# A change to a kernel

A Trainium2 kernel in raw Bass. Each change is traced through the code before it is run; then its result is given, and at the end why.

## The inputs

From the reference program:

~~~python
D_MODEL = 1024
BATCH = 1
SEQ = 512
DEPTH = 2
NORM_EPS = 1e-6
ROPE_BASE = 10000.0
RW_HEADS = 4
RW_HEAD_DIM = 64
RW_DIM = RW_HEADS * RW_HEAD_DIM
RW_DECAY_RANK = 32
RW_A_RANK = 32
RW_V_RANK = 32
RW_GATE_RANK = 64
RW_GN_EPS = 64e-5
RW_IN = 3 * RW_DIM + RW_DECAY_RANK + RW_A_RANK + RW_GATE_RANK
RET_HEADS = 4
RET_HEAD_DIM = 64
RET_DIM = RET_HEADS * RET_HEAD_DIM
RET_CHUNK = 128
RET_IN = 4 * RET_DIM
MLA_HEADS = 8
MLA_NOPE = 64
MLA_ROPE = 32
MLA_V = 64
MLA_Q_RANK = 384
MLA_KV_RANK = 256
MLA_DIM = MLA_HEADS * MLA_V
MLA_IN = MLA_Q_RANK + MLA_KV_RANK + MLA_ROPE
ATTN_BLOCK = 128
IN_DIM = RW_IN + RET_IN + MLA_IN
MIX_DIM = RW_DIM + RET_DIM + MLA_DIM
D_FF = -(-(8 * D_MODEL) // (3 * 256)) * 256
N_EVEN = (DEPTH + 1) // 2
N_ODD = DEPTH // 2
RG_WIDTH = D_MODEL
RG_HEADS = 8
RG_HEAD_DIM = RG_WIDTH // RG_HEADS
RG_CONV = 4
RG_C = 8.0
RG_CONV_LEFT = 2
SC_WIDTH = D_MODEL
SC_CONV = 3
SC_CONV_LEFT = 1
EVEN_IN = 2 * RG_WIDTH + 4 * SC_WIDTH
GLA_HEADS = 4
def setup_inputs(seed=0):
    out = dict(first_inputs(seed))
    for name, value in second_inputs(seed + 1).items():
        if name != "x":
            out[name + "_2"] = value
    return out
def setup_inputs(seed=0):
    import zlib
    import numpy as np
    out = dict(_drawn_inputs(seed))
    spreads = {}
    factors = {'rw_gn_b': 3.125,
     'rw_v0': 28.192,
     'mla_q_norm': 3.71,
     'rg_gate_b_2': 8.0,
     'rw_v1': 6.404,
     'rw_v2': 6.641}
    for name, (base, spread) in spreads.items():
        noise = np.random.default_rng([zlib.crc32(name.encode()), seed]).standard_normal(out[name].shape)
        drawn = base * np.exp(spread * noise) if base else spread * noise
        out[name] = jnp.asarray(drawn.astype(out[name].dtype))
    for name, factor in factors.items():
        out[name] = (out[name] * factor).astype(out[name].dtype)
    return out
~~~

## The kernel

This version passes the check below. Parts that the changes do not touch are left out, as marked.

~~~python
from collections import deque
from contextlib import ExitStack
import numpy as np
import concourse.bass as bass
from concourse import mybir
ALU = mybir.AluOpType
ACT = mybir.ActivationFunctionType
F32 = mybir.dt.float32
F32R = mybir.dt.float32r
I32 = mybir.dt.int32
AX_X = mybir.AxisListType.X
P = 128
D = 1024
T = 512
NT = T // P
DT = D // P
# ... lines 17 to 36 left out
GLA_CHUNK = 64
# ... lines 38 to 170 left out
def pack_slabs(x):
# ... lines 172 to 213 left out
    for m in range(DT):
        xa, za, xb, gb, gc, zb = (n * D + m * P for n in range(6))
# ... lines 216 to 282 left out
def two_blocks(nc, x_in, pos_in, slabs_in, par_in, small_in, gates_in, con_in, gain_in, out):
    with ExitStack() as ctx:
# ... lines 285 to 318 left out
        def A(t, n=1):
            return arena[:, t:t + n, :]
# ... lines 321 to 495 left out
        def taken(key):
            _, who, count = book[key]
            return released[who], count
        block = ctx.enter_context(nc.Block())
        @block.tensor
        def _(pe):
# ... lines 502 to 570 left out
            def norm_sum(tag):
                pe.wait_ge(ones_loaded, 16)
                pe.wait_ge(squares_summed, cnt.next(squares_summed))
                gemm(("ss", tag), "act", rows, [cst("ones")], [A(51)[:, 0, :]])
# ... lines 575 to 949 left out
            def norm_sum_both():
                pe.wait_ge(squares_summed, cnt.next(squares_summed))
                gemm(("ss", "even"), "act", rows, [cst("ones")], [A(10)[:, 0, :]])
                gemm(("ss", "final"), "act", rows, [cst("ones")], [A(51)[:, 0, :]])
# ... lines 954 to 973 left out
            for m in range(DT):
                w = split_tiles(split_slab(f"even_out{m}"), 0, 2 * DT)
                split_gemm(("eo", m), "act", [w[k] for k in EVEN_ORDER], [mix[k] for k in EVEN_ORDER],
# ... lines 977 to 982 left out
            gemm(("ss", "even_post"), "act", rows, [cst("ones")] * 2, [A(51)[:, 0, :], A(50)[:, 0, :]], output_squares)
# ... lines 984 to 1005 left out
            def odd_norm_sum():
                pe.wait_ge(odd_squares_summed, 1)
                gemm(("ss", "odd"), "act", rows, [cst("ones")], [A(8)[:, 0, :]])
# ... lines 1009 to 1058 left out
            def gla_scores(hd):
                long, short = (group(("gs", hd, n), "dve") for n in range(2))
                early, late = slice(0, GLA_CHUNK), slice(GLA_CHUNK, P)
                for j in range(NT):
                    js = slice(j * P, (j + 1) * P)
                    ss = slice(j * GLA_CHUNK, (j + 1) * GLA_CHUNK)
# ... lines 1065 to 1068 left out
                    pe.matmul(short[early, ss], keys[1][:, early], queries[1][:, early], start=(j == 0), stop=(j == NT - 1))
                    mm = pe.matmul(short[late, ss], keys[0][:, late], queries[0][:, late], start=(j == 0), stop=(j == NT - 1))
# ... lines 1071 to 1171 left out
        def _(act):
# ... lines 1173 to 1178 left out
            def inverse_root(key, to, n, eps=0):
                act.wait_ge(psum_ready, finished(key))
                b = bank(key)
                f(to, b[:, :], ACT.Ln, bias=epsilon[:, eps:eps + 1], scale=1.0 / n).then_inc(cnt.up(act_done), 1)
                act.wait_ge(cnt.sem, cnt.value)
                f(to, to, ACT.Exp, scale=-0.5).then_inc(cnt.up(act_released), 1)
# ... lines 1185 to 1216 left out
            for l in range(DEPTH):
# ... lines 1218 to 1242 left out
                inverse_root(("ss", ("attn", l)), rstd[:, :], D)
# ... lines 1244 to 1255 left out
                inverse_root(("mqs", l), A(51)[:, 0, :], Q_RANK)
                inverse_root(("mkvs", l), A(52)[:, 0, :], KV_RANK)
# ... lines 1258 to 1348 left out
                for hp in range(2):
                    inverse_root(("rss", l, hp), A(hp)[:, 0, :], 64)
# ... lines 1351 to 1399 left out
                for hp in range(2):
                    inverse_root(("yvar", l, hp), A(51 + hp)[:, 0, :], RW_HD, 1)
# ... lines 1402 to 1411 left out
                inverse_root(("ss", ("ffn", l)), rstd[:, :], D)
# ... lines 1413 to 1429 left out
                        for m in range(DT):
                            prepare(f"down{l}_{m}_0")
                for m in range(DT):
                    prepare(f"down{l}_{m}_1")
                    act.wait_ge(*taken(("down", l, m, 1)))
                    if l == DEPTH - 1:
                        if m >= 2:
                            act.wait_ge(gained_used, cnt.next(gained_used))
                        f(A(8 + m % 2)[:, 0, :], h[:, m, :], ACT.Square, scale=pr("final_norm", m)).then_inc(cnt.up(act_done), 1)
                        square_and_high(m, both_gains[:, m:m + 1], HN_HIGHS[m])
                    else:
                        square_and_high(m, pr(f"attn_norm{l + 1}", m), HN_HIGHS[m])
                act.wait_ge(square_used, cnt.next(square_used))
            prepare("even_xa_za0")
            act.preload_act_table_set(ROOTS)
            inverse_root(("ss", "even"), rstd[:, :], D, 3)
            inverse_root(("ss", "final"), A(28)[:, 0, :], D)
            def recurrence(m):
                for d in range(2):
                    for g in range(2):
                        act.wait_ge(psum_ready, finished(("gate_ri", m, d, g)))
                        b = bank(("gate_ri", m, d, g))
                        if m and d == 0 and g == 0:
                            act.wait_ge(gated_ready, cnt.next(gated_ready))
                        f(A(26 + 2 * d + g)[:, 0, :], b[:, :], ACT.Sigmoid,
                                     bias=pr("gate_b", (d * 2 + g) * DT + m)).then_inc(cnt.up(act_released), 1)
                act.wait_ge(cnt.sem, cnt.value)
                if m == 0:
                    prepare("even_xa_za1")
                for d in range(2):
                    r = A(26 + 2 * d)[:, 0, :]
                    f(A(48 + d)[:, 0, :], r, ACT.Tanh, scale=splus[:, d * DT + m:d * DT + m + 1]).then_inc(cnt.up(act_done), 1)
                    f(rg_a(d), r, ACT.Exp, scale=sp_t[:, 1, d * DT + m:d * DT + m + 1]).then_inc(cnt.up(act_done), 1)
                act.wait_ge(cnt.sem, cnt.value)
                for d in range(2):
                    f(A(26 + 2 * d)[:, 0, :], rg_a(d), ACT.Square).then_inc(cnt.up(conv_padded), 1)
                for d in range(2):
                    act.wait_ge(sqrt_ready, cnt.next(sqrt_ready))
                    f(A(48 + d)[:, 0, :], A(48 + d)[:, 0, :], ACT.Sqrt).then_inc(cnt.up(ebuf_used), 1)
            def gate_silu(m):
                if m >= 2:
                    act.wait_ge(mix_even_ready, cnt.next(mix_even_ready))
                scaled_silu(("za", m), A(21 + m % 2)[:, 0, :])
            def mix_high(k):
                high(EVEN_HIGH[k], A(k)[:, 0, :])
            gate_silu(0)
            for m in range(DT):
                prepare(f"even_xb_gc{m}")
                recurrence(m)
                if m < DT - 1:
                    prepare(f"even_xa_za{m + 1}")
                    prepare(f"even_gb_zb{m}")
                    gate_silu(m + 1)
                    if m:
                        act.wait_ge(silu_used, cnt.next(silu_used))
                    scaled_silu(("zb", m), A(25)[:, 0, :])
            prepare(f"even_gb_zb{DT - 1}")
            act.wait_ge(silu_used, cnt.next(silu_used))
            act.wait_ge(gated_ready, cnt.next(gated_ready))
            for k in EVEN_ORDER[0:7]:
                mix_high(k)
            act.wait_ge(psum_ready, finished(("zb", DT - 1)))
            act.wait_ge(mix_even_ready, cnt.next(mix_even_ready, 2))
            for k in EVEN_ORDER[7:11]:
                mix_high(k)
            scaled_silu(("zb", DT - 1), A(25)[:, 0, :])
            for k in EVEN_ORDER[11:15]:
                mix_high(k)
            prepare("even_out0")
            act.wait_ge(silu_used, cnt.next(silu_used))
            mix_high(EVEN_ORDER[15])
            act.preload_act_table_set(ROOTS)
            def outputs(name, tag, slab_of, base):
                for m in range(DT):
                    prepare(slab_of(m))
                    if m == DT - 1:
                        act.wait_ge(square_used, cnt.next(square_used))
                        act.wait_ge(psum_ready, finished((name, m)))
                        f(A(49 + m % 2)[:, 0, :], bank((name, m))[:, :], ACT.Square).then_inc(cnt.up(last_square_ready), 1)
                        at = slab_index["odd_qk1"]
# ... lines 1510 to 1516 stand in the diff
                    if m >= 2:
# ... lines 1518 to 1523 stand in the diff
                f(R(HN_HIGHS[m]), h[:, m, :], ACT.Copy, scale=pr("odd_pre", m)).then_inc(cnt.up(high_ready), 1)
                f(A(m)[:, 0, :], h[:, m, :], ACT.Square).then_inc(cnt.up(residual_square_ready), 1)
            slot = slab_index["odd_qk1"] % SLOTS
            f(ring_high[:, slot, SECOND_HALF], ring[:, slot, SECOND_HALF], ACT.Copy).then_inc(cnt.up(slab_high_ready), 1)
            splits.append("odd_qk1")
            prepare("odd_qk2")
            inverse_root(("ss", "odd"), rstd[:, :], D)
            prepare("odd_qk3")
            prepare("odd_lr")
            def gla_logs(hd):
                for d in range(2):
                    act.wait_ge(psum_ready, finished(("gz", hd, d)))
                    z = gla_t(hd, d, 1)
                    f(z, bank(("gz", hd, d))[:, :], ACT.Abs).then_inc(cnt.up(act_done), 1)
                    act.wait_ge(cnt.sem, cnt.value)
                    f(z, z, ACT.Exp, scale=-1.0).then_inc(cnt.up(act_done), 1)
                    act.wait_ge(cnt.sem, cnt.value)
                    f(z, z, ACT.Ln, bias=1.0).then_inc(cnt.up(gla_log_ready), 1)
            def gla_exps(hd):
                for half in range(2):
                    act.wait_ge(psum_ready, finished(("gc", hd, half)))
                    for d in range(2):
                        cum = bank(("gc", hd, half))[:, d * 256:(d + 1) * 256].rearrange("p (j t) -> p j t", t=GLA_CHUNK)
                        end = GLA_CHUNK - 1 if d == 0 else 0
                        f(halves(gla_t(hd, d, 1))[:, :, half, :], cum, ACT.Exp, scale=1 / 16.0).then_inc(cnt.up(act_done), 1)
                        f(halves(gla_t(hd, d, 2))[:, :, half, :], cum, ACT.Exp, scale=-1 / 16.0).then_inc(cnt.up(act_done), 1)
                        filled = cnt.value
                        f(gla_dec[:, hd % 3, d, :].rearrange("p (j s) -> p j s", s=2)[:, :, half], cum[:, :, end],
                          ACT.Exp, scale=1 / 16.0).then_inc(cnt.up(act_released if d else act_done), 1)
                act.wait_ge(act_done, filled)
                for d in range(2):
                    middle = GLA_CHUNK - 1 if d == 0 else GLA_CHUNK
                    f(gla_pair(hd, d)[:, :, middle::P], cst("ones")[:, 0:2 * NT].rearrange("p (a j) -> p a j", a=2),
                      ACT.Copy).then_inc(cnt.up(gla_exps_ready), 1)
            for n in range(4):
                prepare(f"odd_v{n}")
                if 1 <= n <= 2:
                    gla_exps(n - 1)
                if n < 2:
                    gla_logs(n)
                if n == 0:
                    act.wait_ge(rstd_column_ready, cnt.next(rstd_column_ready))
                for jj in range(2):
                    act.wait_ge(psum_ready, finished(("gv", n, jj)))
                    b = bank(("gv", n, jj))
                    dst = A(8 + 4 * jj, 4).rearrange("p (i a) d -> p i (a d)", i=2)
                    for i in range(2):
                        ins = f(dst[:, i, n * 256:(n + 1) * 256], b[:, i * 256:(i + 1) * 256], ACT.Copy,
                                scale=rstd_token[:, 2 * jj + i:2 * jj + i + 1])
                        ins.then_inc(cnt.up(act_released if i else act_done), 1)
            for m in range(8):
                if m < 6:
                    prepare(f"odd_r{m // 2}")
                scaled_silu(("gr", m), A(16 + m)[:, 0, :])
            act.preload_act_table_set(ROOTS)
            def gla_kt(hd):
                for d in range(2):
                    copy_out(("gkt", hd, d), A(GLA_KT + d)[:, 0, :])
            def gla_out(hd):
                if hd >= 2:
                    act.wait_ge(gla_o_used, cnt.next(gla_o_used))
                for eh in range(2):
                    act.wait_ge(psum_ready, finished(("go", hd, eh)))
                    b = bank(("go", hd, eh))
                    f(gla_out_tile(hd, eh), b[:, :], ACT.Copy).then_inc(cnt.up(act_done), 1)
                    f(gla_square_tile(hd, eh), b[:, :], ACT.Square).then_inc(cnt.up(act_released), 1)
            def gla_inverse_root(hd):
                inverse_root(("gss", hd), gla_root_tile(hd), GLA_DV)
            def gla_highs(hd):
                act.wait_ge(gla_mix_ready, cnt.next(gla_mix_ready))
                for m in (2 * hd, 2 * hd + 1):
                    high(16 + m, A(gla_mix(m))[:, 0, :])
            def tokens(j):
                for n in range(2):
                    copy_out(("ht", j, n), token_h(j, n))
            gla_kt(0)
            gla_logs(2)
            tokens(0)
            gla_kt(1)
            gla_exps(2)
# ... lines 1604 to 1624 left out
            for n in range(2):
                for j in range(NT):
# ... lines 1627 to 1630 left out
                    if n == 0:
                        f(out_rstd[:, 0, j:j + 1], out_squares[:, j, 0:1], ACT.Identity, bias=epsilon[:, 0:1],
                          scale=1.0 / D).then_inc(cnt.up(act_done), 1)
                        if j == NT - 1:
                            prepare("odd_out1_0")
                    else:
                        f(out_rstd[:, 1, j:j + 1], out_squares[:, j, 1:2], ACT.Ln, bias=out_rstd[:, 0, j:j + 1],
                          scale=1.0 / D).then_inc(cnt.up(act_done), 1)
# ... lines 1639 to 1641 left out
        def _(dve):
# ... lines 1643 to 1758 left out
            for l in range(DEPTH):
# ... lines 1760 to 1803 left out
                dve.wait_ge(*taken(("ss", ("attn", l))))
# ... lines 1805 to 2054 left out
                dve.wait_ge(*taken(("ss", ("ffn", l))))
# ... lines 2056 to 2089 left out
            dve.wait_ge(*taken(("ss", "even")))
            rstd_squared = A(52)[:, 0, :]
            tt(rstd_squared, rstd[:, :], rstd[:, :], MUL).then_inc(cnt.up(dve_done), 1)
            dve.wait_ge(*taken(("ss", "final")))
# ... lines 2094 to 2116 left out
                    dve.wait_ge(cnt.sem, cnt.value)
                    step = slice(None) if d == 0 else slice(None, None, -1)
                    dve.tensor_tensor_scan(A(50 + d)[:, 0, step], rg_a(d)[:, step], i[:, step], 0.0,
                                                  MUL, ADD).then_inc(cnt.up(gated_ready if d else dve_done), 1)
                dve.wait_ge(gated_ready, m + 1)
                dve.wait_ge(cnt.sem, cnt.value)
                tt(A(50)[:, 0, :], A(50)[:, 0, :], A(51)[:, 0, :], ADD).then_inc(cnt.up(dve_done), 1)
                dve.wait_ge(cnt.sem, cnt.value)
                tt(A(m)[:, 0, :], A(50)[:, 0, :], A(21 + m % 2)[:, 0, :], MUL).then_inc(cnt.up(mix_even_ready), 1)
            def convolved(m):
                ua = A(19 + m % 2)[:, 0, :]
                scaled(("xa", m), xa[:, 2:2 + T])
                scale_bank(("za", m))
                dve.wait_ge(dve_released, taken(("xa", m))[1])
                ts(ua, xa[:, 0:T], pr("conv_w", m), pr("conv_b", m), MUL, ADD).then_inc(cnt.up(dve_done), 1)
                for k in range(1, 4):
                    dve.wait_ge(cnt.sem, cnt.value)
                    stt(ua, xa[:, k:k + T], pr("conv_w", k * DT + m), ua, MUL, ADD).then_inc(cnt.up(conv_ready if k == 3 else dve_done), 1)
            def short_conv_input(m):
                dve.wait_ge(psum_ready, finished(("xb", m)))
                tt(A(23)[:, 0, :], bank(("xb", m))[:, :], rstd_squared, MUL).then_inc(cnt.up(dve_released), 1)
            def short_conv(m):
                c = A(24)[:, 0, :]
                dve.wait_ge(psum_ready, finished(("gc", m)))
                b = bank(("gc", m))
                dve.wait_ge(*taken(("xb", m)))
                tt(xg[:, 1:1 + T], b[:, :], A(23)[:, 0, :], MUL).then_inc(cnt.up(dve_released), 1)
                dve.wait_ge(cnt.sem, cnt.value)
                ts(c, xg[:, 0:T], pr("sc_w", m), None, MUL).then_inc(cnt.up(dve_done), 1)
                for k in range(1, 3):
                    dve.wait_ge(cnt.sem, cnt.value)
                    stt(c, xg[:, k:k + T], pr("sc_w", k * DT + m), c, MUL, ADD).then_inc(cnt.up(dve_done), 1)
                dve.wait_ge(cnt.sem, cnt.value)
            def mix_low(k):
                low(k, A(k)[:, 0, :], EVEN_HIGH[k])
            convolved(0)
            for m in range(DT):
                c, yb = A(24)[:, 0, :], A(DT + m)[:, 0, :]
                prepare(f"even_xb_gc{m}")
                short_conv_input(m)
                if m:
                    gated_inputs(m)
                    short_conv(m)
                else:
                    short_conv(m)
                    gated_inputs(m)
                    prepare("even_xa_za1")
                gated(m)
                if m < DT - 1:
                    prepare(f"even_xa_za{m + 1}")
                    convolved(m + 1)
                prepare(f"even_gb_zb{m}")
                dve.wait_ge(psum_ready, finished(("gb", m)))
                b = bank(("gb", m))
                tt(yb, b[:, :], c, MUL).then_inc(cnt.up(dve_released), 1)
                last = m == DT - 1
                if last:
                    for k in EVEN_ORDER[0:7]:
                        mix_low(k)
                scale_bank(("zb", m))
                dve.wait_ge(*taken(("gb", m)))
                tt(yb, yb, rstd[:, :], MUL).then_inc(cnt.up(dve_done), 1)
                if last:
                    for k in EVEN_ORDER[7:11]:
                        mix_low(k)
                dve.wait_ge(cnt.sem, cnt.value)
                dve.wait_ge(*taken(("zb", m)))
                tt(yb, yb, A(25)[:, 0, :], MUL).then_inc(cnt.up(silu_used), 1)
            for k in EVEN_ORDER[11:15]:
                mix_low(k)
            prepare("even_out0")
            mix_low(EVEN_ORDER[15])
            def post_norm(tag, gain, signal, slab_of, base, pre=None):
                sum_squares(lambda m: prepare(slab_of(m)))
                slot = slab_index["odd_qk1"] % SLOTS
                dve.wait_ge(odd_half_high, 1)
                tt(ring_low[:, slot, FIRST_HALF], ring[:, slot, FIRST_HALF], ring_high[:, slot, FIRST_HALF].bitcast(F32),
                   SUB).then_inc(cnt.up(odd_half_split), 1)
                dve.wait_ge(*taken(("ss", tag)))
                gained = []
# ... lines 2197 to 2203 stand in the diff
                        dve.wait_ge(dve_done, gained[m - 1])
                        tt(h[:, m - 1, :], h[:, m - 1, :], A(base + m - 1)[:, 0, :], ADD).then_inc(cnt.up(signal), 1)
                    if pre and m >= 2:
                        gained_low(m - 2, pr(pre, m - 2), HN_LOWS[m - 2], HN_HIGHS[m - 2])
                dve.wait_ge(slab_high_ready, cnt.next(slab_high_ready))
                tt(ring_low[:, slot, SECOND_HALF], ring[:, slot, SECOND_HALF], ring_high[:, slot, SECOND_HALF].bitcast(F32),
                   SUB).then_inc(cnt.up(slab_split), 1)
                splits.append("odd_qk1")
            post_norm("even_post", "even_post", residual_ready, lambda m: f"even_out{m}", 16, "odd_pre")
            prepare("odd_qk2")
            dve.wait_ge(*taken(("ss", "odd")))
            cp(stat[:, 0, 0:1], stat[:, 1, 0:1]).then_inc(cnt.up(rstd_token_ready), 1)
            for m in range(8):
                dve.wait_ge(psum_ready, finished(("qk", m)))
                stt(A(m)[:, 0, :], bank(("qk", m))[:, :], P ** -0.5 if m < 4 else 1.0, rstd[:, :], MUL,
                    MUL).then_inc(cnt.up(dve_released), 1)
                prepare(f"odd_qk{m // 2}")
            prepare("odd_lr")
            dve.memset(A(24)[GATE_BIAS:GATE_BIAS + 1, 0, :], 1.0).then_inc(cnt.up(gate_ones_ready), 1)
            scaled("lr", A(24)[0:32, 0, :], slice(0, 32))
            norm_columns("odd")
            def gla_log_gates(hd):
                for d in range(2):
                    dve.wait_ge(gla_log_ready, cnt.next(gla_log_ready))
                    stt(gla_t(hd, d, 0), bank(("gz", hd, d))[:, :], 0.0, gla_t(hd, d, 1), MIN, SUB).then_inc(cnt.up(dve_released), 1)
            def gla_decayed(hd):
                for d in range(2):
                    dve.wait_ge(gla_exps_ready, cnt.next(gla_exps_ready))
                    kst, q, k = (gla_t(hd, d, i) for i in range(3))
                    dve.wait_ge(*taken(("qk", 7)))
                    if d == 0:
                        dec = gla_dec[:, hd % 3, :, :].rearrange("p d (j s) -> p d j s", s=2)
                        tt(gla_through[:, hd % 3, :, :], dec[:, :, :, 0], dec[:, :, :, 1], MUL).then_inc(cnt.up(dve_done), 1)
                    tt(k, k, A(4 + hd)[:, 0, :], MUL).then_inc(cnt.up(dve_done), 1)
                    tt(q, q, A(hd)[:, 0, :], MUL).then_inc(cnt.up(dve_done), 1)
                    dve.wait_ge(dve_done, cnt.value - 1)
                    to_end = gla_dec[:, hd % 3, d, 1 - d::2, None].broadcast_to((P, NT, P))
                    ch = lambda ap: ap.rearrange("p (j t) -> p j t", t=P)
                    tt(ch(kst), ch(k), to_end, MUL).then_inc(cnt.up(gla_inputs_ready if d else dve_done), 1)
            def gla_reads(hd):
                for d in range(2):
                    from_start = gla_dec[:, hd % 3, d, d::2, None].broadcast_to((P, NT, P))
                    ch = lambda ap: ap.rearrange("p (j t) -> p j t", t=P)
                    tt(ch(gla_read(hd, d)), ch(gla_t(hd, d, 1)), from_start, MUL).then_inc(cnt.up(gla_reads_ready if d else dve_done), 1)
            def gla_masked(hd):
                f4 = lambda ap: ap.rearrange("p (j t) -> p j t", t=P)
                pt = A(GLA_PT + hd % 2)[:, 0, :]
                within = (A(47)[:, 0, :] if hd == 3 else ring_tile(ring_high_plain, 6))[:, 0:256].rearrange(
                    "p (j t) -> p j t", t=GLA_CHUNK)
                if hd == 0:
                    dve.wait_ge(psum_ready, finished(("gr", 7)))
                for n in range(2):
                    dve.wait_ge(psum_ready, finished(("gs", hd, n)))
                tt(f4(pt), f4(bank(("gs", hd, 0))[:, :]), cst("gla_long")[:, None, :].broadcast_to((P, NT, P)),
                   MUL).then_inc(cnt.up(dve_released), 1)
                tt(within, bank(("gs", hd, 1))[:, 0:256].rearrange("p (j t) -> p j t", t=GLA_CHUNK),
                   cst("gla_short")[:, None, :].broadcast_to((P, NT, GLA_CHUNK)), MUL).then_inc(cnt.up(dve_released), 1)
                dve.wait_ge(cnt.sem, cnt.value)
                for half in range(2):
                    r = slice(GLA_CHUNK * half, GLA_CHUNK * (half + 1))
                    own = halves(pt)[r, :, half, :]
                    tt(own, own, within[r], ADD).then_inc(cnt.up(gla_pt_ready if half else dve_done), 1)
            def gla_states(hd):
                dve.wait_ge(psum_ready, finished(("gkv", hd, 0)))
                both = (flat(35, 3) if hd % 2 else ring_low_plain[:, OUT_SLOT, :])[:, 0:512]
                cp(both, bank(("gkv", hd, 0))[:, :]).then_inc(cnt.up(dve_released), 1)
                for step in range(1, NT - 1):
                    dve.wait_ge(psum_ready, finished(("gkv", hd, step)))
                    dve.wait_ge(cnt.sem, cnt.value)
                    b = bank(("gkv", hd, step))
                    for d in range(2):
                        j = step if d == 0 else NT - 1 - step
                        stt(gla_state(hd, d, step + 1), gla_state(hd, d, step), gla_through[:, hd % 3, d, j:j + 1],
                            b[:, d * 256:(d + 1) * 256], MUL, ADD).then_inc(cnt.up(dve_released if d else dve_done), 1)
            def gla_gated(hd):
                dve.wait_ge(*taken(("gss", hd)))
                for eh in range(2):
                    o = gla_out_tile(hd, eh)
                    stt(o, o, pr("gla_norm", eh), gla_root_tile(hd), MUL, MUL).then_inc(cnt.up(dve_done), 1)
                dve.wait_ge(cnt.sem, cnt.value)
# ... lines 2284 to 2452 left out
def kernel(**inputs):
# ... lines 2454 to 2456 left out
    arrays = {
# ... lines 2458 to 2464 left out
        "gain_in": np.ascontiguousarray(np.broadcast_to(x["odd_norm_post_2"][0], (P, D))),
# ... lines 2466 to 2468 left out
    out = nc.dram_tensor("out", (P, NT, D), F32, kind="ExternalOutput").ap()
# ... lines 2470 to 2472 left out
    return y.transpose(1, 0, 2).reshape(1, T, D)
~~~

## The check

Each version is built for the chip and then run in the instruction-level simulator with its race detector on. The run must end, and the outputs must be finite and agree with the reference within bounds. A version can fail by a data race, a semaphore race, a deadlock, NaN or inf, wrong values, a read of memory that it has not written, or a refusal by the build. The simulator fills memory that was never written with NaN and refuses most reads of bytes that still belong to an earlier tile.

## Change 1, to the kernel above

~~~diff
--- before.py
+++ after.py
@@ -1510,7 +1510,6 @@
                         act.wait_ge(slab_loaded[at % SLOTS], 16 * (at // SLOTS + 1))
                         f(ring_high[:, at % SLOTS, FIRST_HALF], ring[:, at % SLOTS, FIRST_HALF],
                           ACT.Copy).then_inc(cnt.up(odd_half_high), 1)
-                        inverse_root(("ss", tag), A(52)[:, 0, :], D)
                     copy_out((name, m), A(base + m)[:, 0, :])
                     if m == DT - 1:
                         break
@@ -1518,6 +1517,7 @@
                         act.wait_ge(square_used, cnt.next(square_used))
                     act.wait_ge(cnt.sem, cnt.value)
                     f(A(49 + m % 2)[:, 0, :], A(base + m)[:, 0, :], ACT.Square).then_inc(cnt.up(square_ready), 1)
+                inverse_root(("ss", tag), A(52)[:, 0, :], D)
             outputs("eo", "even_post", lambda m: f"even_out{m}", 16)
             for m in range(DT):
                 act.wait_ge(residual_ready, cnt.next(residual_ready))
@@ -2197,7 +2197,6 @@
                 for m in range(DT + 2):
                     if m < DT:
                         y = A(base + m)[:, 0, :]
-                        dve.wait_ge(*taken(("eo", m)))
                         stt(y, y, pr(gain, m), A(52)[:, 0, :], MUL, MUL).then_inc(cnt.up(dve_done), 1)
                         gained.append(cnt.value)
                     if 1 <= m <= DT:
~~~

### Trace

1. Hunks in order.
   - Hunk 1 removes `inverse_root(("ss", tag), A(52)[:, 0, :], D)` from the `m == DT - 1` branch of `outputs` on ScalarE. It touches the `("ss","even_post")` PSUM bank, A(52), and semaphores psum_ready, act_done and act_released.
   - Hunk 2 adds the same call after the `for m` loop, so it follows `copy_out(("eo", 7), A(23))`.
   - Hunk 3 removes `dve.wait_ge(*taken(("eo", m)))` in front of each in-place `stt` on A(16+m) in `post_norm`.

2. ScalarE order. At m=0..6 the loop does `copy_out(("eo",m), A(16+m))`, waits on `cnt.sem`, then squares A(16+m) into A(49 + m % 2). At m=7 it waits square_used and psum_ready, squares the bank into A(50) with last_square_ready, copies the ring half with odd_half_high, then runs `copy_out`, then `break`. The new call has the indentation of the `for`, so it runs once, after the break. The order of releases was ss, eo7; it is now eo7, ss.

3. Which count does `taken(("ss", tag))` carry? `taken` returns `released[who], count` from `book`. The booking lines are left out. The printed users show `group(("gs", hd, n), "dve")` and `gemm(key, "act", ...)` naming the releaser in the tensor block, which is traced first and must know counts to reuse banks. There, `split_gemm(("eo", m), "act", ...)` for m=0..7 precedes `gemm(("ss", "even_post"), "act", ...)`. On that reading, if eo7 has count N, ss has N+1. The new ScalarE order delivers exactly that: eo7's copy makes N, the Exp in `inverse_root` makes N+1. `norm_sum_both` likewise books even before final, and ScalarE releases them in that order.

4. Does losing the eo waits leave A(16+m) unordered? `post_norm` executes `dve.wait_ge(*taken(("ss", tag)))` before the loop, on the same act_released semaphore. Reaching N+1 needs every one of the N+1 increments, including eo0 to eo7; no assumption about which increment arrived last is required. For m=0, A(16) was counted at N−7; for m=4, A(20) at N−3; for m=7, A(23) at N. All are below N+1. The PSUM page of the Trainium skill says that engine-attached updates fire on completion, so the copies have landed. The removed wait was covered, and the suspicion closes on the ss wait.

5. Does `stt` overwrite A(16+m) while ScalarE still squares it? Squares for m=0..6 signal square_ready and feed the sum that the ss gemm reads, A(51); the m=7 Square, into A(50), reads the bank, not A(23). The Exp also waits psum_ready for ss. The body of `sum_squares` is left out, but its place before the ss wait is unchanged.

6. Is A(52) complete before its reads? Ln writes it with act_done, `act.wait_ge(cnt.sem, cnt.value)` orders the Exp, and the Exp raises act_released to N+1. VectorE waits for that. Its earlier contents, `rstd_squared`, are last read by `short_conv_input(7)`, ahead of the even_out phase; the write only moves later.

7. Can the move form a cycle? ScalarE raises last_square_ready and odd_half_high before copying eo7. The copy needs only ("eo",7) finished, already awaited by the Square. TensorE's ss gemm needs A(51) and A(50), neither of which needs `inverse_root`. VectorE's `odd_half_high` wait is met before ScalarE blocks on ss. After ss, VectorE raises residual_ready, for which ScalarE waits only after `outputs`. No cycle.

8. Are bank reuses disturbed? eo7's bank may be retaken at N, now reached only after its copy; ss's bank at N+1, after Ln and Exp. In the earlier order the first of the two increments came from ss, so the new order is the tighter match.

9. Counter state. `cnt` ends `outputs` on act_released from the Exp. The next ScalarE statement is `act.wait_ge(residual_ready, ...)`, not a wait on `cnt.sem`. Inside `inverse_root`, `cnt.up(act_done)` is immediately before the wait that uses it. `prepare` bodies are left out, but none lies between the moved positions. The ROOTS preload stands before `outputs`, with only Square, Copy, Ln and Exp around it, as before.

10. Weighing: the riskiest access is the unguarded `stt` on A(23) at m=7, closed by `dve.wait_ge(*taken(("ss", tag)))` once ss is released after eo7. The residue of doubt is the unseen booking code: a count for ss below eo7's would expose that access to a race. The order in the tensor block speaks against it. The forecast is that the version passes, with slightly later normalisation.

Verdict before the run: it passes the check (chance of passing: 91 in 100).

### Result

The version passed the check. It also gave the right result on a Trainium2 chip.

## Why change 1 passed

A near version deadlocked:

~~~text
DeadlockException: Deadlock detected!
simulate(): machine quiescent with 72 timeline(s) still parked — deadlock:
  core 0 I-10296: parked on SemWait { wait: SyncWait { sync_type: semaphore, id: 117, ant_name: Some("parts_ready"), wait_mode: sem_ge_imm, wait_value: Some(127), wait_reg: None }, receive_overhead_ns: 29 }
  core 0 I-
~~~

From that version to this one:

~~~diff
--- before.py
+++ after.py
@@ -1518,4 +1518,5 @@
                     act.wait_ge(cnt.sem, cnt.value)
                     f(A(49 + m % 2)[:, 0, :], A(base + m)[:, 0, :], ACT.Square).then_inc(cnt.up(square_ready), 1)
+                inverse_root(("ss", tag), A(52)[:, 0, :], D)
             outputs("eo", "even_post", lambda m: f"even_out{m}", 16)
             for m in range(DT):
~~~

The riskiest place is the normalisation in `post_norm`: `stt(y, y, pr(gain, m), A(52)[:, 0, :], MUL, MUL)` overwrites A(16+m) with no wait on `("eo", m)` left. What keeps it right is `dve.wait_ge(*taken(("ss", tag)))`, together with the re-added `inverse_root(("ss", tag), A(52)[:, 0, :], D)` after the loop. On ScalarE the eight `copy_out` calls each precede that call, so its Exp raises act_released last. With ss counted after eo7, the ss wait needs every one of these increments and so covers every eo copy as well as A(52). The order of the calls comes from the printed code, and the count of ss is read from the order in the tensor block, since the booking lines are left out; that an engine-attached increment fires on completion comes from the Trainium skill's PSUM page.

The near version lacks exactly this call. Nothing in the printed lines then releases the `("ss", "even_post")` bank or raises act_released for it, so the ss wait on VectorE falls one short, residual_ready is never raised, and ScalarE stops at `act.wait_ge(residual_ready, ...)`. The message fits: the machine is quiescent with 72 timelines parked, among them one on parts_ready at 127. That is likely a downstream wait; the message does not name the ss wait itself, and the lines for parts_ready are left out.

The trace in hindsight. The forecast was right. Step 4 decided it, with step 3's order: the ss wait, on a count after eo7's, covers all eight copies. Its counts recompute: eo0 at N−7, eo4 at N−3, eo7 at N, ss at N+1.

Step 3 rests on the left-out booking lines, inferring eo before ss from the tensor block; step 5 leaves the body of `sum_squares` unseen, and step 9 the `prepare` bodies. The pass shows no race and no cycle on the simulated run, which settles step 10's doubt for the simulator; the chip's right result is a separate run. Step 10 names the wrong tile for its doubt: with the new ScalarE order, a count for ss just below eo7's would be reached by eo7's copy, so A(23) would be safe and the exposed read would be that of A(52). Step 2 places the call once, after the break; the near version shows that its absence stops the machine.

To carry over. When per-item waits are dropped in favour of one later wait on the same semaphore, check that the count of that wait cannot be reached without every item's increment, and that the moved call that makes this increment still stands exactly once.
